# A change to a kernel

A Trainium2 kernel in raw Bass. Each change is traced through the code before it is run; then its result is given, and at the end why.

## The inputs

From the reference program:

~~~python
D_MODEL = 1024
BATCH = 1
SEQ = 512
DEPTH = 2
PLE_DIM = 256
N_EVEN = (DEPTH + 1) // 2
N_ODD = DEPTH // 2
A_WIDTH = D_MODEL // 2
A_GROUPS = 4
A_GROUP_DIM = A_WIDTH // A_GROUPS
A_CHUNK = 128
B_HEADS = 4
B_HEAD_DIM = (D_MODEL // 2) // B_HEADS
B_WIDTH = B_HEADS * B_HEAD_DIM
B_CONV = 4
B_CHUNK = 64
C_HEADS = 8
C_HEAD_DIM = D_MODEL // (2 * C_HEADS)
C_VALUE_DIM = 2 * C_HEAD_DIM
Q_BLOCK = 128
D_FF = 4 * D_MODEL
EVEN_IN = 2 * A_WIDTH + 4 * B_WIDTH + 2 * B_HEADS
NORM_EPS = 1e-6
RES_SCALE = 0.5
CHUNK = 64
CONV_DIM = D_MODEL // 2
CONV_WIDTH = 3
HG_HEADS = 4
HG_DK = 128
HG_DV = (D_MODEL // 2) // HG_HEADS
HG_FDIM = HG_HEADS * HG_DK
HG_WIDTH = HG_HEADS * HG_DV
SB_HEADS = 16
SB_HEAD_DIM = D_MODEL // SB_HEADS
SB_WIDTH = SB_HEADS * SB_HEAD_DIM
D_FF_2 = 4 * D_MODEL
N_EVEN_2 = (DEPTH + 1) // 2
N_ODD_2 = DEPTH // 2
AB_IN = 3 * CONV_DIM + 2 * HG_FDIM + 2 * HG_WIDTH
AB_MIX = CONV_DIM + HG_WIDTH
EPS = 1e-6
_drawn_inputs = setup_inputs
def setup_inputs(seed=0):
    out = dict(first_inputs(seed))
    for name, value in second_inputs(seed + 1).items():
        if name != "x":
            out[name + "_2"] = value
    return out
def setup_inputs(seed=0):
    import zlib
    import numpy as np
    out = dict(_drawn_inputs(seed))
    spreads = {}
    factors = {'gmlp_v_gain': 3.249,
     'attn_q_gain': 2.854,
     'attn_k_gain': 3.046,
     'ln_ple': 4.688,
     'norm_mix_2': 6.713,
     'norm_mlp_2': 46.01,
     'hg_norm_2': 200.0,
     'lb_logits_2': 8.0,
     'q_norm_2': 200.0,
     'k_norm_2': 200.0,
     'w_qkv_2': 8.0,
     'w_out_c_2': 8.0}
    for name, (base, spread) in spreads.items():
        noise = np.random.default_rng([zlib.crc32(name.encode()), seed]).standard_normal(out[name].shape)
        drawn = base * np.exp(spread * noise) if base else spread * noise
        out[name] = __import__('jax').numpy.asarray(drawn.astype(out[name].dtype))
    for name, factor in factors.items():
        out[name] = (out[name] * factor).astype(out[name].dtype)
    return out
~~~

## The kernel

This version passes the check below. Parts that the changes do not touch are left out, as marked.

~~~python
import math
from contextlib import ExitStack
import concourse.bass as bass
from concourse import mybir
F32 = mybir.dt.float32
F32R = mybir.dt.float32r
I32 = mybir.dt.int32
U32 = mybir.dt.uint32
ALU = mybir.AluOpType
ACT = mybir.ActivationFunctionType
AX_X = mybir.AxisListType.X
P = 128
T = 512
NT = T // P
D = 1024
ND = D // P
# ... lines 17 to 22 left out
class Steps:
    def __init__(self, sem, names, first=0):
        self.sem, self.names, self.n, self.first = sem, list(names), 0, first
        assert len(set(self.names)) == len(self.names)
    def __call__(self, name):
        assert self.names[self.n % len(self.names)] == name, (self.names[self.n % len(self.names)], name)
        self.n += 1
        return self.sem, 1
    def at(self, unit, name):
        return self.sem, (unit - self.first) * len(self.names) + self.names.index(name) + 1
    def before(self, unit):
        return self.sem, unit * len(self.names)
def vector_rows():
    rows, at = [], 0
# ... lines 37 to 49 left out
def program(nc: bass.Bass, dram, out, upto="end"):
    rows, col, n_tables = vector_rows()
    ctx = ExitStack()
    with ctx:
        def sb(name, shape, dt=F32):
            return ctx.enter_context(nc.sbuf_tensor(name, shape, dt))
        def sem(name):
            return ctx.enter_context(nc.semaphore(name))
# ... lines 58 to 62 left out
        w_raw = sb("w_raw", [P, 4, ND, P])
        w_hi = sb("w_hi", [P, 4, ND, P], F32R)
        w_lo = sb("w_lo", [P, 4, ND, P], F32R)
# ... lines 66 to 68 left out
        ident = sb("ident", [P, P])
        ones = sb("ones", [P, P])
# ... lines 71 to 74 left out
        ident_r = sb("ident_r", [P, P], F32R)
# ... lines 76 to 80 left out
        small = sb("small", [P, 96])
# ... lines 82 to 86 left out
        ps = [ctx.enter_context(nc.psum_tensor(f"ps{i}", [P, T], F32)) for i in range(2)]
        pair = [ctx.enter_context(nc.psum_tensor(f"pair{i}", [P, 2, T], F32)) for i in range(3)]
        ps += [pair[i // 2][:, i % 2, :] for i in range(6)]
        w_load = [sem(f"w_load{s}") for s in range(4)]
        w_cut_hi = sem("w_cut_hi")
        w_ready = sem("w_ready")
        mm_done = sem("mm_done")
        bank_free = [sem(f"bank_free{j}") for j in range(4)]
        phase_end = {e: sem(f"phase_end_{e}") for e in ("pe", "act", "dve")}
        def loaded(q, j):
            return w_load[j], 16 * q + 16
        def ready(q, j):
            return w_ready, 4 * q + j + 1
        def done(q, j):
            return mm_done, 4 * q + j + 1
        def freed(q, j):
            return bank_free[j], q + 1
# ... lines 104 to 116 left out
        quads, n_quads = {}, 0
# ... lines 118 to 140 left out
        out_sent = sem("out_sent")
# ... lines 142 to 164 left out
        def blocks(a):
            return a.rearrange("p (b t) -> p b t", t=P)
        def over_blocks(mask):
            return mask.unsqueeze(1).to_broadcast([P, NT, P])
# ... lines 169 to 224 left out
        def weight_chunk(sp, q, j, src):
            if not (isinstance(q, int) and q == 0):
                sp.wait_ge(*ready(q - 1, j))
            sp.dma_start(w_raw[:, j, :, :], src.rearrange("(k p) n -> p k n", p=P)).then_inc(w_load[j], 16)
        def half_chunk(sp, q, j, src):
            sp.wait_ge(*ready(q - 1, j))
            sp.dma_start(w_raw[:, j, :, :].rearrange("p (k n) c -> p k (n c)", n=2),
                         src.rearrange("(k p) m -> p k m", p=P)).then_inc(w_load[j], 16)
# ... lines 233 to 263 left out
        def mlp_stream(sp, i, quarter):
            w1, w2 = mlp_w[i]
            for n in range(16):
# ... lines 267 to 269 left out
                else:
                    weight_chunk(sp, q, n % 4, w2[bass.ds(quarter * 1024, 1024), (n - 8) * P:(n - 7) * P])
        def with_ada(i, quarter):
            return i < 2 and quarter is not LAST_QUARTER
# ... lines 274 to 276 left out
            return range(8 + 8 * (n - 8) // 6, 8 + 8 * (n - 7) // 6) if n < 14 else range(0)
        def ada_load_one(queue, layer, quarter, m):
            part, k = divmod(m, ND)
            queue.wait_ge(ada_read, 16 * quarter + (48 * layer + m + 1))
            src = dram["ada_w_2"][layer][k * P:(k + 1) * P, bass.ds(quarter * 2 * D + part * D, D)]
            queue.dma_start(ada_w[:, m % 4, :], src).then_inc(ada_load[m % 4], 16)
# ... lines 283 to 288 stand in the diff
        def cut_hi(q, j):
            for k in HALVES:
                last = nc.gpsimd.tensor_scalar(w_hi[:, j, k, :], w_raw[:, j, k, :], 1.0, 1.0, ALU.mult, ALU.mult)
            last.then_inc(w_cut_hi, 1)
        def cut_lo(pool, q, j):
            pool.wait_ge(w_cut_hi, 4 * q + j + 1)
            for k in QUARTERS:
                last = nc.gpsimd.tensor_tensor(w_lo[:, j, k, :], w_raw[:, j, k, :], w_hi[:, j, k, :].bitcast(F32),
                                               ALU.subtract)
            last.then_inc(w_ready, 1)
        def slot_free():
            nc.gpsimd.tensor_tensor(slot_mark[:, 0:1], slot_mark[:, 1:2], slot_mark[:, 1:2], ALU.subtract)
# ... lines 301 to 307 stand in the diff
            with pool.Fori(1, n_quads) as q:
                for j in range(4):
                    pool.wait_ge(*loaded(q, j))
                    pool.wait_ge(*done(q - 1, j))
                    slot_free()
                    cut_hi(q, j)
                    cut_lo(pool, q, j)
        def dense(pe, q, j, hi, lo, rhs_ready=None, ks=range(ND), wide=False, apart=None):
            if ks[0] == 0:
# ... lines 317 to 319 left out
                elif j >= 2 and not wide:
                    pe.wait_ge(bank_free[j - 2], q + 1)
                elif not (isinstance(q, int) and q == 0):
                    if j < 2:
                        pe.wait_ge(bank_free[j + 2], q)
                    if wide:
                        pe.wait_ge(bank_free[j], q)
# ... lines 327 to 335 left out
        def dense_pair(pe, first, second, hi, lo, rhs_ready, wide=False, within=None, ahead=None, lag=3):
# ... lines 337 to 346 left out
        consts_ready = sem("consts_ready")
# ... lines 348 to 350 left out
        y_half = [sem("y_half0"), sem("y_half1")]
        y_turned, first_hi, first_lo = sem("y_turned"), sem("first_hi"), sem("first_lo")
# ... lines 353 to 362 left out
        def small_loads():
# ... lines 364 to 370 left out
            loads.append((lam_in[:, :, :], dram["diff_lambda"].to_broadcast([P, 4, 64])))
            loads.append((gates_b[:, 0:4], dram["gdn_a_log"].to_broadcast([P, 4])))
            loads.append((gates_b[:, 4:8], dram["gdn_dt_bias"].to_broadcast([P, 4])))
            loads.append((gmlp_ws[:, :, :], dram["gmlp_ws"][0].rearrange("g t s -> t g s")))
            loads.append((gmlp_bs[:, :, :], dram["gmlp_bs"].to_broadcast([P, 4, P])))
            loads.append((gates_w[:, :, :], dram["w_in_e"][0].rearrange("(k p) n -> p k n", p=P)[:, :, 3072:3080]))
            return loads
        BY_ACT = 11
        def load_small(queue, some):
            with nc.allow_non_contiguous_dma(reason="eight columns of w_in_e"):
                for dst, src in some:
                    queue.dma_start(dst, src).then_inc(small_load, 16)
# ... lines 383 to 393 stand in the diff
        rows_in_table = [max(at + n - t * P for _, at, n in rows if at // P == t) for t in range(n_tables)]
        n_small = 16 * (len(rows) + 4 + 6 - 1)
        def setup_gpsimd():
            nc.gpsimd.iota(idx[:, :], [[1, P]], base=0, channel_multiplier=-1,
                           allow_small_or_imprecise_dtypes=True).then_inc(iota_done, 1)
            nc.gpsimd.iota(s_idx, [[0, P]], base=0, channel_multiplier=1).then_inc(iota_done, 1)
            nc.gpsimd.iota(t_idx, [[1, P]], base=0, channel_multiplier=0).then_inc(iota_done, 1)
# ... lines 401 to 408 stand in the diff
                nc.scalar.activation(tt[:, 0:2, :].rearrange("p a t -> p (a t)"), x_in[:, b, :], ACT.Square,
                                     accum_out=squares_sum[:, b:b + 1]).then_inc(*token("sq"))
                act.wait_ge(*token.at(b, "sq"))
                nc.scalar.activation(token_ln[:, b:b + 1], squares_sum[:, b:b + 1], ACT.Ln, scale=1.0 / D, bias=eps_col
                                     ).then_inc(*token("ln"))
# ... lines 414 to 419 stand in the diff
                nc.scalar.activation(x_hi[:, k, :], ps[2 + k % 4][:, :], ACT.Identity, scale=vt[:, k:k + 1]
                                     ).then_inc(first_hi, 1)
        def small_exps(act):
            act.wait_ge(for_act, 1)
            nc.scalar.activation(small[:, 40:42], small[:, 38:40], ACT.Exp).then_inc(acted, 1)
# ... lines 425 to 442 stand in the diff
                r = rows_in_table[t]
                last = nc.tensor.transpose(ps[4][:, t * P:t * P + r], table_in[0:r, t, :], ident[0:r, 0:r])
            last.then_inc(table_turned, 1)
            for g in range(4):
                last = nc.tensor.transpose(ps[5][:, g * P:(g + 1) * P], gmlp_ws[:, g, :], ident[:, :])
            last.then_inc(ws_turned, 1)
        def raw_turn(pe, r):
            b, half = divmod(r, 2)
            if r:
                pe.wait_ge(raw_copied, r)
            for n in range(4):
                last = nc.tensor.transpose(ps[7][:, n * P:(n + 1) * P], x_in[:, b, (4 * half + n) * P:(4 * half + n + 1) * P],
                                           ident[:, :])
            last.then_inc(raw_turned, 1)
        def raw_copy(v, r):
            b, half = divmod(r, 2)
            v.wait_ge(raw_turned, r + 1)
            nc.vector.tensor_copy(h[:, 4 * half:4 * half + 4, b * P:(b + 1) * P], blocks(ps[7][:, :])).then_inc(raw_copied, 1)
        def ada_sum(pe, layer, quarter, part):
            pe.wait_ge(ada_summed, 2 * quarter + (6 * layer + part + 1))
# ... lines 463 to 466 left out
        def ada_product(v, layer, quarter, m):
            part, k = divmod(m, ND)
            acc, w = ada_acc[:, part, :], ada_w[:, m % 4, :]
            v.wait_ge(ada_load[m % 4], 64 * quarter + (192 * layer + 16 * (m // 4 + 1)))
            if k:
                v.wait_ge(ada_read, 16 * quarter + (4 + 48 * layer + m))
                ins = nc.vector.scalar_tensor_tensor(out=acc, in0=w, scalar=c_silu[:, k:k + 1], in1=acc,
                                                     op0=ALU.mult, op1=ALU.add)
            else:
                v.wait_ge(ada_turned, 2 * quarter + (6 * layer + part + 1))
                ins = nc.vector.tensor_scalar(acc, w, c_silu[:, 0:1], None, ALU.mult)
            ins.then_inc(ada_read, 1)
            if k == ND - 1:
                v.wait_ge(ada_read, 16 * quarter + (4 + 48 * layer + m + 1))
                nc.vector.tensor_copy(small[:, 36:37], ones[:, 0:1]).then_inc(ada_summed, 1)
        def ada_finish(v, layer):
            v.wait_ge(ada_turned, 6 * layer + 8)
            at = 48 * layer
            nc.vector.tensor_tensor(mod[:, at:at + 48], ps[6][:, 0:48], vt[:, col["ada_b_2"] + at:col["ada_b_2"] + at + 48],
                                    ALU.add).then_inc(mod_ready, 1)
# ... lines 487 to 492 left out
        def link(ins):
            chain[0] += 1
            ins.then_inc(setup_dve, 1)
            nc.vector.wait_ge(setup_dve, chain[0])
        def setup_vector(v):
            link(nc.vector.memset(ones[:, :], 1.0))
            link(nc.vector.memset(small[:, :], 0.0))
            link(nc.vector.memset(eps_col, EPS))
            v.wait_ge(iota_done, 3)
            link(nc.vector.tensor_scalar(ident[:, :], idx[:, :], 0.0, None, ALU.is_equal))
            nc.vector.tensor_copy(small[:, 33:34], ones[:, 0:1]).then_inc(consts_ready, 1)
# ... lines 504 to 509 stand in the diff
            nc.vector.tensor_copy(vt[:, 0:ND], ps[6][:, 0:ND]).then_inc(gain_ready, 1)
            v.wait_ge(gain_ready, 1)
            for b in range(NT):
                v.wait_ge(*token.at(b, "rs"))
                for half in range(2):
                    s = slice(half * T, half * T + T)
                    nc.vector.tensor_scalar(y[:, b, s], x_in[:, b, s], token_rs[:, b:b + 1], None, ALU.mult
                                            ).then_inc(y_half[half], 1)
            for k in range(ND):
                v.wait_ge(first_hi, k + 1)
                nc.vector.scalar_tensor_tensor(out=x_lo[:, k, :], in0=ps[2 + k % 4][:, :], scalar=vt[:, k:k + 1],
                                               in1=x_hi[:, k, :].bitcast(F32), op0=ALU.mult, op1=ALU.subtract
                                               ).then_inc(first_lo, 1)
# ... lines 523 to 547 left out
        def small_first(v):
# ... lines 549 to 551 left out
            nc.vector.tensor_copy(small[:, 34:35], ones[:, 0:1]).then_inc(for_act, 1)
# ... lines 553 to 557 left out
            nc.vector.tensor_copy(small[:, 35:36], ones[:, 0:1]).then_inc(for_act, 1)
# ... lines 559 to 604 left out
        def norm_add(v, i, k):
# ... lines 606 to 608 left out
            nc.vector.tensor_tensor(rb[:, 1, :], rb[:, 1, :], squares(i, k), ALU.add).then_inc(*norm_dve(f"acc{k}"))
        def norm_add_last(v, i):
            if i in RAW_INTO:
                v.wait_ge(*norm_act.at(i, "sq6"))
                v.wait_ge(*norm_dve.at(i, "acc5"))
                nc.vector.tensor_tensor(rb[:, 1, :], rb[:, 1, :], squares(i, ND - 2), ALU.add).then_inc(raw_sum, 1)
# ... lines 615 to 618 left out
                nc.vector.tensor_tensor(rb[:, 1, :], rb[:, 1, :], squares(i, ND - 1), ALU.add).then_inc(raw_sum, 1)
# ... lines 620 to 641 left out
        def norm_tensor(pe, i):
            if i in RAW_INTO:
                pe.wait_ge(raw_sum, 2 * i)
                nc.tensor.matmul(norm_bank(i)[:, :], ones[:, :], rb[:, 1, :], start=True, stop=True).then_inc(*norm_pe("sum"))
# ... lines 646 to 651 left out
            nc.tensor.matmul(norm_bank(i)[:, :], ones[:, :], sq[:, 0, :], start=False, stop=True).then_inc(*norm_pe("sum"))
# ... lines 653 to 670 left out
        def full_low(v, i, k, tiles):
            f = FULL.index(i)
            v.wait_ge(*full_act.at(f, f"hi{k}"))
            nc.vector.scalar_tensor_tensor(out=x_lo[:, k, :], in0=tiles[:, k % 3, :], scalar=norm_gain(i, k)[1],
                                           in1=x_hi[:, k, :].bitcast(F32), op0=ALU.add,
                                           op1=ALU.subtract).then_inc(*full_dve(f"lo{k}"))
# ... lines 677 to 688 left out
        def gate_col(block2_layer, half, n):
            if block2_layer is None:
                return 1.0
            c = 48 * block2_layer + 24 * half + 16 + n
            return mod[:, c:c + 1]
        def add_chunk(v, q, j, n, gate, wide=False):
            v.wait_ge(*done(q, j))
            bank = ps[j] if wide else ps[j % 2]
            nc.vector.scalar_tensor_tensor(out=h[:, n, :], in0=bank[:, :], scalar=gate, in1=h[:, n, :],
                                           op0=ALU.mult, op1=ALU.add).then_inc(bank_free[j], 1)
# ... lines 699 to 708 left out
        def half_part(pe, name, half, n, places, mixed=None):
# ... lines 710 to 712 left out
            for k in places:
                if k == 0:
                    pe.wait_ge(*ready(q, j))
                if k == 0 and in_bank_0(name, half):
                    pe.wait_ge(*(half_added(name, half, n - 1) if n else freed(q - 1, 3)))
                elif k == 0:
                    if n == 0 and half == 0 and name == "out_ab":
                        pe.wait_ge(*freed(q - 1, 1))
                    elif n < 2:
                        pe.wait_ge(*freed(q - 1, 2))
                        pe.wait_ge(*freed(q - 1, 3))
# ... lines 724 to 727 left out
                    if n >= 2 and n % 2:
                        pe.wait_ge(*freed(q, j - 1))
# ... lines 730 to 741 left out
        def add_half(v, name, half, n, gate):
            v.wait_ge(*half_done(name, half, n))
            nc.vector.scalar_tensor_tensor(out=h[:, n, :], in0=half_bank(name, half, n)[:, :], scalar=gate,
                                           in1=h[:, n, :], op0=ALU.mult, op1=ALU.add
                                           ).then_inc(bank_free[n // 2] if n % 2 else out_added, 1)
# ... lines 747 to 781 left out
        def is_last(quarter):
            return quarter is LAST_QUARTER
        def mlp_tensor(pe, i, norm_before):
# ... lines 785 to 788 left out
            for u, q, quarter in mlp_quarters(pe, i, i < 2):
                dense_pair(pe, (q, 0), (q, 1), *inner, normed(norm_before), wide=True, lag=3 if norm_before in RAW_INTO else 1,
                           within=first_sum if isinstance(quarter, int) else None)
                for n in range(2, 8):
                    dense(pe, q + n // 4, n % 4, *inner, wide=True)
                dense_pair(pe, (q + 2, 0), (q + 2, 1), *mid, lambda k: mlp_dve.at(u, f"lo{k}"), wide=True)
# ... lines 795 to 802 stand in the diff
                norm_root(act, norm_before)
            for u, q, quarter in mlp_quarters(act, i):
                def ada_loads(n):
                    if with_ada(i, quarter):
                        for m in ada_pieces_at(n):
                            ada_load_one(act, i, quarter, m)
                ada_loads(0)
                ada_loads(1)
                for n in range(8):
                    act.wait_ge(*freed(q + n // 4, n % 4))
# ... lines 813 to 815 left out
                    act.wait_ge(*mlp_act.at(u, f"square{n}"))
                    nc.scalar.activation(mid_hi[:, n, :], tt[:, n % 3, :], ACT.Copy).then_inc(*mlp_act(f"hi{n}"))
                    ada_loads(n + 2)
                for n in range(10, 14):
                    ada_loads(n)
            if next_norm is not None:
# ... lines 822 to 827 stand in the diff
                v.wait_ge(*norm_act.at(norm_before, "rstd"))
            if i == 0:
                small_last(v)
                for slot in range(4):
                    nc.vector.tensor_copy(small[:, 35:36], ones[:, 0:1]).then_inc(ada_read, 1)
                    v.wait_ge(ada_read, slot + 1)
                for slot in range(2):
                    nc.vector.tensor_copy(small[:, 35:36], ones[:, 0:1]).then_inc(ada_turned, 1)
                    v.wait_ge(ada_turned, slot + 1)
            for u, q, quarter in mlp_quarters(v, i):
                def beside(n):
                    if with_ada(i, quarter):
                        for m in ada_pieces_at(n):
                            ada_product(v, i, quarter, m)
                def rest(n):
                    v.wait_ge(*mlp_act.at(u, f"hi{n}"))
                    nc.vector.tensor_tensor(mid_lo[:, n, :], tt[:, n % 3, :], mid_hi[:, n, :].bitcast(F32),
                                            ALU.subtract).then_inc(*mlp_dve(f"lo{n}"))
                for n in range(8):
                    v.wait_ge(*done(q + n // 4, n % 4))
                    if n >= 2:
                        v.wait_ge(*mlp_act.at(u, f"square{n - 2}"))
                    if norm_before in RAW_INTO:
                        nc.vector.scalar_tensor_tensor(out=relu[:, n % 2, :], in0=ps[n % 4][:, :], scalar=0.0, in1=rs[:, :],
                                                       op0=ALU.max, op1=ALU.mult).then_inc(bank_free[n % 4], 1)
                    else:
                        nc.vector.tensor_scalar(relu[:, n % 2, :], ps[n % 4][:, :], 0.0, None, ALU.max
                                                ).then_inc(bank_free[n % 4], 1)
                    if n:
                        rest(n - 1)
# ... lines 858 to 869 stand in the diff
        p_t = take([2, T])
        ple_gate = take([2, T])
        ple_pe = Steps(sem("ple_pe"), ["p0", "p1"] + [f"proj{n}" for n in range(8)])
        ple_act = Steps(sem("ple_act"), ["p0", "p1"])
        ple_dve = Steps(sem("ple_dve"), [f"mul{n}" for n in range(8)] + ["add"])
        def ple_loads(act, i):
            act.dma_start(ple_w[:, :, :], dram["w_ple_proj"][i].rearrange("(k p) n -> p k n", p=P)).then_inc(ple_load, 16)
            act.dma_start(p_in[:, :, :], dram["p"][i][0].rearrange("(b p) n -> p b n", p=P)).then_inc(ple_load, 16)
        def ple_tensor(pe, i, norm_before):
            q = quads[f"ple{i}"]
            def turned_p():
                pe.wait_ge(ple_load, 32 * i + 32)
                pe.wait_ge(*freed(q - 1, 3))
# ... lines 883 to 900 left out
        def ple_scalar(act, i, norm_before, next_norm):
            for k in range(2):
                act.wait_ge(*ple_pe.at(i, f"p{k}"))
                nc.scalar.activation(p_t[:, k, :], ps[3 + k][:, :], ACT.Copy).then_inc(*ple_act(f"p{k}"))
            norm_root(act, norm_before)
            q = quads[f"ple{i}"]
            for n in range(8):
                act.wait_ge(*freed(q + n // 4, n % 4))
# ... lines 909 to 916 left out
        def ple_vector(v, i, norm_before, next_norm):
            q = quads[f"ple{i}"]
            def logits(n):
                v.wait_ge(*done(q + n // 4, n % 4))
                nc.vector.tensor_tensor(ple_gate[:, n % 2, :], ps[n % 2][:, :], rs[:, :], ALU.mult
                                        ).then_inc(bank_free[n % 4], 1)
# ... lines 923 to 926 left out
            for n in range(8):
# ... lines 928 to 936 left out
                nc.vector.tensor_tensor(h[:, n, :], h[:, n, :], tt[:, n % 3, :], ALU.add).then_inc(ple_add, 1)
# ... lines 938 to 959 left out
        def gmlp_tensor(pe):
            dense_pair(pe, *gmlp_chunks(0), x_hi, x_lo, normed(0), ahead=lambda k: y_turn(pe, k + 4) if k < 4 else None)
            for g in range(4):
# ... lines 963 to 972 left out
                pe.wait_ge(*freed(*gmlp_chunks(g)[1]))
                nc.tensor.matmul(ps[2][:, :], ones[:, :], gm_v, start=True, stop=True).then_inc(*gmlp_pe("mean"))
# ... lines 975 to 978 left out
                nc.tensor.matmul(ps[3][:, :], ones[:, :], sq[:, 0, :], start=True, stop=True).then_inc(*gmlp_pe("var"))
# ... lines 980 to 1011 left out
        def gmlp_scalar(act):
            def front(g):
                for (q, j), bufs in zip(gmlp_chunks(g), (gm_us, gm_vs)):
                    act.wait_ge(*done(q, j))
                    if g >= 2:
                        act.wait_ge(*gmlp_dve.at(g - 2, "us"))
                    nc.scalar.activation(bufs[:, g % 2, :], ps[j % 2][:, :], ACT.Gelu_apprx_tanh
                                         ).then_inc(bank_free[j], 1)
# ... lines 1020 to 1022 left out
            def high(g):
                act.wait_ge(*gmlp_dve.at(g, "us"))
                nc.scalar.activation(m_hi[:, g, :], tt[:, 0, :], ACT.Copy).then_inc(gm_hi, 1)
            front(0)
            for g in range(4):
# ... lines 1028 to 1042 left out
                nc.scalar.activation(gm_nat.rearrange("p b t -> p (b t)"), ps[4][:, :], ACT.Copy).then_inc(*gmlp_act("nat"))
# ... lines 1044 to 1058 left out
        def gmlp_vector(v):
# ... lines 1060 to 1063 left out
            for g in range(4):
                gm_u, gm_v = gm_us[:, g % 2, :], gm_vs[:, g % 2, :]
                v.wait_ge(*freed(*gmlp_chunks(g)[1]))
                v.wait_ge(*gmlp_pe.at(g, "mean"))
                nc.vector.scalar_tensor_tensor(out=gm_xc, in0=ps[2][:, :], scalar=-1.0 / P, in1=gm_v, op0=ALU.mult,
                                               op1=ALU.add).then_inc(*gmlp_dve("xc"))
# ... lines 1070 to 1097 left out
                nc.vector.scalar_tensor_tensor(out=blocks(gm_s), in0=blocks(ps[5][:, :]), scalar=vt[:, c:c + 1],
                                               in1=over_blocks(gmlp_bs[:, g, :]), op0=ALU.mult,
                                               op1=ALU.add).then_inc(*gmlp_dve("s"))
# ... lines 1101 to 1135 left out
        def gates_raw(act):
            act.wait_ge(*gates_pe.at(0, "logits"))
            nc.scalar.activation(ga_raw[0:8, :], ps[6][0:8, :], ACT.Copy).then_inc(*gates_act("raw"))
# ... lines 1139 to 1148 left out
        def gates_first(v):
            v.wait_ge(*gates_pe.at(0, "turn"))
            logits = ps[6][:, 0:32].rearrange("p (b e) -> p b e", e=8)
            nc.vector.tensor_tensor(ga_x, logits[:, :, 4:8], gates_b[:, 4:8].unsqueeze(1).to_broadcast([P, NT, 4]),
                                    ALU.add).then_inc(*gates_dve("x"))
        def gates_rest(v):
# ... lines 1155 to 1157 left out
            nc.vector.scalar_tensor_tensor(out=ga_x, in0=ga_x, scalar=0.0, in1=ga_e, op0=ALU.max,
                                           op1=ALU.add).then_inc(*gates_dve("sp"))
# ... lines 1160 to 1393 left out
        def delta_conv(v, u, i, steps=range(4)):
            x, buf = (("q", dl_q), ("k", dl_k), ("v", dl_v))[i]
            src = ps[i % 2]
            for n in steps:
                t = taps[:, 3 * (3 - n) + i:3 * (3 - n) + i + 1]
                if n == 0:
                    v.wait_ge(*dconv_dve.at(u, "taps"))
                    v.wait_ge(*done(quads["delta"] + u, i))
                    ins = nc.vector.tensor_scalar(buf, src[:, :], t, None, ALU.mult)
                else:
                    v.wait_ge(*dconv_dve.at(u, f"{x}_tap{n - 1}"))
                    ins = nc.vector.scalar_tensor_tensor(out=buf[:, n:T], in0=src[:, 0:T - n], scalar=t,
# ... lines 1406 to 1474 left out
                nc.vector.tensor_tensor(dl_at, ps[4][:, :], dl_dtb, ALU.mult).then_inc(*delta_dve("at"))
# ... lines 1476 to 1547 left out
        class Front:
# ... lines 1549 to 1577 left out
            def parts(self, pe, u, i, half):
# ... lines 1579 to 1584 left out
                x, w, ks = ((("v", u, range(0, 4)), ("v", u, range(4, 8))),
# ... lines 1586 to 2102 left out
        def hgrn_tensor(pe):
# ... lines 2104 to 2142 left out
            for u in range(4):
# ... lines 2144 to 2160 left out
                pe.wait_ge(*freed(*hgrn_chunk(u, "v")))
# ... lines 2162 to 2192 left out
        def hgrn_scalar(act):
            def conv(n):
                if n:
                    act.wait_ge(*conv_dve.at(n - 1, "t"))
                for c, buf in enumerate((cv_b, cv_c)):
                    q, j = conv_chunk(n, c)
                    act.wait_ge(*done(q, j))
                    nc.scalar.activation(buf, ps[j % 2][:, :], ACT.Copy).then_inc(bank_free[j], 1)
            def conv_high(n):
                act.wait_ge(*conv_dve.at(n, "t"))
                nc.scalar.activation(m_hi[:, n, :], tt[:, 0, :], ACT.Copy).then_inc(*conv_act("hi"))
            def gates(u):
                q, j = hgrn_chunk(u, "f")
                act.wait_ge(*done(q, j))
                nc.scalar.activation(hg_f, hgrn_bank(u, "f")[:, :], ACT.Sigmoid).then_inc(bank_free[j], 1)
                q, j = hgrn_chunk(u, "g")
                act.wait_ge(*done(q, j))
# ... lines 2210 to 2216 left out
            def plain(u, x, buf):
                q, j = hgrn_chunk(u, x)
                act.wait_ge(*done(q, j))
                nc.scalar.activation(buf, hgrn_bank(u, x)[:, :], ACT.Copy).then_inc(bank_free[j], 1)
# ... lines 2221 to 2230 left out
            def o_high(u):
                act.wait_ge(*hout_dve.at(u, "o_g"))
                nc.scalar.activation(m_hi[:, 4 + u, :], tt[:, 0, :], ACT.Copy).then_inc(*hout_act("o_hi"))
# ... lines 2234 to 2243 left out
            for u in range(4):
# ... lines 2245 to 2253 left out
                nc.scalar.activation(hg_vn, ps[7][:, :], ACT.Copy).then_inc(*hgrn_act("vn"))
                decay(u, 4)
                act.wait_ge(*hgrn_pe.at(u, "k_turn"))
                nc.scalar.activation(hg_kn, ps[5][:, :], ACT.Copy).then_inc(*hgrn_act("kn"))
# ... lines 2258 to 2269 left out
                nc.scalar.activation(hg_o, ps[2][:, :], ACT.Copy).then_inc(*hout_act("o_raw"))
# ... lines 2271 to 2274 left out
        def hgrn_vector(v):
            nc.vector.memset(hg_reset, 1.0).then_inc(hg_reset_done, 1)
            v.wait_ge(hg_reset_done, 1)
            nc.vector.memset(blocks(hg_reset)[:, :, 0:1], 0.0).then_inc(hg_reset_done, 1)
            v.wait_ge(hg_reset_done, 2)
            def conv(n):
                q, j = conv_chunk(n, 2)
                v.wait_ge(*done(q, j))
                v.wait_ge(*freed(*conv_chunk(n, 1)))
                nc.vector.tensor_tensor(cv_u, ps[j % 2][:, :], cv_c, ALU.mult).then_inc(bank_free[j], 1)
                v.wait_ge(*freed(q, j))
# ... lines 2286 to 2293 left out
                v.wait_ge(*freed(*conv_chunk(n, 0)))
# ... lines 2295 to 2298 left out
            def forget(u):
                q, j = hgrn_chunk(u, "f")
                v.wait_ge(*freed(q, j))
# ... lines 2302 to 2304 left out
                nc.vector.tensor_scalar(hg_ks[:, u % 2, :], hg_f, -1.0, 1.0, ALU.mult, ALU.add).then_inc(*hfront_dve("k"))
            def gate(u):
# ... lines 2307 to 2309 left out
                nc.vector.tensor_tensor(g, hgrn_bank(u, "g")[:, :], g, ALU.mult).then_inc(bank_free[j], 1)
# ... lines 2311 to 2324 left out
            def joined(u, l):
# ... lines 2326 to 2329 left out
                if l == 0:
                    v.wait_ge(*freed(*hgrn_chunk(u, "q")))
# ... lines 2332 to 2346 left out
            def gated(u):
# ... lines 2348 to 2352 left out
                v.wait_ge(*freed(*hgrn_chunk(u, "g")))
# ... lines 2354 to 2367 left out
            for u in range(4):
# ... lines 2369 to 2418 left out
                for b in (1, 2):
                    s, last_token = slice(b * P, (b + 1) * P), (b + 1) * P - 1
                    v.wait_ge(*hgrn_dve.at(u, f"s{b - 1}"))
                    nc.vector.scalar_tensor_tensor(out=hg_s[:, b, :], in0=hg_s[:, b - 1, :],
                                                   scalar=hg_eb[:, last_token:last_token + 1], in1=ps[7][:, s],
                                                   op0=ALU.mult, op1=ALU.add).then_inc(*hgrn_dve(f"s{b}"))
# ... lines 2425 to 2433 left out
        def project(name, next_norm, mixed, layer2=None, last_sum=None):
            return (lambda e: project_tensor(e, name, mixed, last_sum), lambda e: project_scalar(e, name, next_norm),
                    lambda e: project_vector(e, name, layer2, next_norm))
        def mlp(i, norm_before, next_norm, layer2=None):
# ... lines 2438 to 2450 left out
        plan = [("", (opening(setup_tensor, gmlp_tensor), opening(setup_scalar, gmlp_scalar),
                      opening(setup_vector, gmlp_vector)))]
        if has("delta"):
            plan += [("loose", (delta_tensor, delta_scalar, delta_vector))]
# ... lines 2455 to 2462 left out
            plan += [("loose", (attn_tensor, attn_scalar, attn_vector))]
# ... lines 2464 to 2470 left out
        if has("conv"):
            plan += [("loose", norm(6)), ("loose", (hgrn_tensor, hgrn_scalar, hgrn_vector))]
        if has("out_ab"):
            plan += [("loose", project("out_ab", 7, mixed_by(hout_dve, 4), 0,
                                       last_sum=lambda pe: hgrn_summed(pe, 3)))]
        if has("mlp2"):
            plan += [("loose", norm(7)), ("loose", mlp(2, 7, 8, 0))]
        if has("stick"):
            plan += [("loose", norm(8)), ("loose", (stick_tensor, stick_scalar, stick_vector))]
        if has("out_c"):
            plan += [("loose", project("out_c", 9, lambda k: (st_lo, k + 1), 1))]
        if has("mlp3"):
# ... lines 2483 to 2511 stand in the diff
            setup_sync(sp)
            stream(sp)
            finish_sync(sp)
        @block.gpsimd
        def _(pool):
# ... lines 2517 to 2519 left out
        def _(pe):
            ph = Phases(pe, "pe")
            for fence, phase in plan:
# ... lines 2523 to 2527 left out
        def _(act):
# ... lines 2529 to 2535 left out
        def _(v):
# ... lines 2537 to 2547 left out
def kernel(**inputs):
# ... lines 2549 to 2553 left out
    arrays, dram = {}, {}
    for name in _INS:
        a = _np.ascontiguousarray(inputs[name])
        arrays[f"in_{name}_dram"] = a
        dram[name] = nc.dram_tensor(f"in_{name}_dram", a.shape, _mybir.dt.from_np(a.dtype), kind="ExternalInput").ap()
# ... lines 2559 to 2562 left out
~~~

## The check

Each version is built for the chip and then run in the instruction-level simulator with its race detector on. The run must end, and the outputs must be finite and agree with the reference within bounds. A version can fail by a data race, a semaphore race, a deadlock, NaN or inf, wrong values, a read of memory that it has not written, or a refusal by the build. The simulator fills memory that was never written with NaN and refuses most reads of bytes that still belong to an earlier tile. The race detector takes semaphore waits and drains, with what follows from them, as order. Queue order serves between TensorE's matmuls and transposes, except in the row-tile case below; on another engine it does not order a compute instruction's write after an earlier compute instruction's read, whatever the distance. It also counts as data races, when nothing orders them, two engines on one PSUM bank and 32-partition quadrant, reads included; two matmuls from different row tiles of one tiling mode into one bank and quadrant; and two Pool instructions in which different Q7 cores both read or both write the same 16 partitions, the cores being counted from each operand's start partition. A wait on an engine's compute instruction covers its earlier compute instructions. Most reads of SBUF or PSUM bytes last written under another tensor's name are refused, padding included.

## Change 1, to the kernel above

~~~diff
--- before.py
+++ after.py
@@ -283,6 +283,7 @@
         def gmlp_weight(sp, c):
             weight_chunk(sp, quads["gmlp"] + c // 4, c % 4,
                          dram["w_in_e"][0][:, bass.ds((c % 2) * 512 + (c // 2) * P, P)])
+        first_half, first_cut = sem("first_half"), sem("first_cut")
         slot_mark, slot_marked = sb("slot_mark", [P, 2]), sem("slot_marked")
         HALVES = [slice(k, k + 4) for k in range(0, ND, 4)]
         QUARTERS = [slice(k, k + 2) for k in range(0, ND, 2)]
@@ -301,7 +302,19 @@
         def cut_stream(pool):
             nc.gpsimd.memset(slot_mark[:, 1:2], 0.0).then_inc(slot_marked, 1)
             pool.wait_ge(slot_marked, 1)
-            for j in range(4):
+            pool.wait_ge(first_half, 16)
+            nc.gpsimd.tensor_scalar(w_hi[:, 0, 0:4, :], w_raw[:, 0, 0:4, :], 1.0, 1.0, ALU.mult, ALU.mult).then_inc(first_cut, 1)
+            pool.wait_ge(first_cut, 1)
+            for k in QUARTERS[0:2]:
+                nc.gpsimd.tensor_tensor(w_lo[:, 0, k, :], w_raw[:, 0, k, :], w_hi[:, 0, k, :].bitcast(F32), ALU.subtract)
+            pool.wait_ge(*loaded(0, 0))
+            nc.gpsimd.tensor_scalar(w_hi[:, 0, 4:8, :], w_raw[:, 0, 4:8, :], 1.0, 1.0, ALU.mult, ALU.mult).then_inc(w_cut_hi, 1)
+            pool.wait_ge(w_cut_hi, 1)
+            for k in QUARTERS[2:4]:
+                last = nc.gpsimd.tensor_tensor(w_lo[:, 0, k, :], w_raw[:, 0, k, :], w_hi[:, 0, k, :].bitcast(F32),
+                                               ALU.subtract)
+            last.then_inc(w_ready, 1)
+            for j in range(1, 4):
                 pool.wait_ge(*loaded(0, j))
                 cut_hi(0, j)
                 cut_lo(pool, 0, j)
@@ -383,11 +396,15 @@
         def setup_sync(sp):
             def x_rows(b):
                 sp.dma_start(x_in[:, b, :], dram["x"][0][b * P:(b + 1) * P, :]).then_inc(x_block[b], 16)
+            def first_weight(ks, landed):
+                sp.dma_start(w_raw[:, 0, ks, :],
+                             dram["w_in_e"][0][:, 0:P].rearrange("(k p) n -> p k n", p=P)[:, ks, :]).then_inc(landed, 16)
             x_rows(0)
             x_rows(1)
-            gmlp_weight(sp, 0)
+            first_weight(HALVES[0], first_half)
             x_rows(2)
             x_rows(3)
+            first_weight(HALVES[1], w_load[0])
             for c in range(1, 4):
                 gmlp_weight(sp, c)
             load_small(sp, small_loads()[BY_ACT:])
@@ -401,8 +418,8 @@
         def setup_scalar(act):
             gain, *others = small_loads()[:BY_ACT]
             act.dma_start(*gain).then_inc(gain_load, 16)
-            load_small(act, others)
             exp_and_ln()
+            load_small(act, others[:5])
             act.wait_ge(consts_ready, 1)
             for b in range(NT):
                 act.wait_ge(x_block[b], 16)
@@ -414,6 +431,9 @@
                 act.wait_ge(*token.at(b, "ln"))
                 nc.scalar.activation(token_rs[:, b:b + 1], token_ln[:, b:b + 1], ACT.Exp, scale=-0.5
                                      ).then_inc(*token("rs"))
+                if b == 1:
+                    load_small(act, others[5:8])
+            load_small(act, others[8:])
             act.wait_ge(gain_ready, 1)
             for k in range(ND):
                 act.wait_ge(y_turned, k + 1)
@@ -425,18 +445,28 @@
             act.wait_ge(for_act, 2)
             nc.scalar.activation(small[:, 56:68], small[:, 44:56], ACT.Exp).then_inc(acted, 1)
         def y_turn(pe, n):
-            pe.wait_ge(y_half[n // 4], NT)
-            if n >= 4:
-                pe.wait_ge(first_lo, n - 3)
+            pe.wait_ge(y_half[1], NT)
+            pe.wait_ge(first_lo, n - 3)
             for b in range(NT):
                 last = nc.tensor.transpose(ps[2 + n % 4][:, b * P:(b + 1) * P], y[:, b, n * P:(n + 1) * P], ident[:, :])
             last.then_inc(y_turned, 1)
         def setup_tensor(pe):
+            def unread_passes(n):
+                for _ in range(n):
+                    nc.tensor.matmul(blocks(ps[1][:, :]), ident_r[:, :], over_blocks(ident_r[:, :]), start=True, stop=True)
             pe.wait_ge(consts_ready, 1)
             pe.wait_ge(gain_load, 16)
             nc.tensor.transpose(ps[6][:, 0:ND], table_in[0:ND, 0, :], ident[0:ND, 0:ND]).then_inc(gain_turned, 1)
-            for n in range(4):
-                y_turn(pe, n)
+            pe.wait_ge(consts_ready, 2)
+            unread_passes(16)
+            for b in range(NT):
+                if b > 1:
+                    unread_passes(4)
+                pe.wait_ge(y_half[0], b + 1)
+                for n in range(4):
+                    last = nc.tensor.transpose(ps[2 + n][:, b * P:(b + 1) * P], y[:, b, n * P:(n + 1) * P], ident[:, :])
+                    if b == NT - 1:
+                        last.then_inc(y_turned, 1)
         def tables_turned(pe):
             pe.wait_ge(small_load, n_small)
             for t in range(n_tables):
@@ -504,6 +534,7 @@
             link(nc.vector.tensor_scalar(upper[:, :], idx[:, :], 0.0, None, ALU.is_ge))
             link(nc.vector.tensor_scalar(upper_s[:, :], idx[:, :], 0.0, None, ALU.is_gt))
             link(nc.vector.tensor_copy(ident_r[:, :], ident[:, :]))
+            nc.vector.tensor_copy(small[:, 33:34], ones[:, 0:1]).then_inc(consts_ready, 1)
             link(nc.vector.tensor_scalar(barred[:, :], upper[:, :], -BIG, None, ALU.mult))
             link(nc.vector.tensor_scalar(lower_s[:, :], idx[:, :], 0.0, None, ALU.is_lt))
             v.wait_ge(gain_turned, 1)
@@ -795,8 +826,12 @@
                 for n in range(1, 8):
                     if n > 1:
                         dense(pe, q + 2 + n // 4, n % 4, *mid, wide=True)
+                    if i == 3 and is_last(quarter) and 1 <= n <= 5:
+                        finish_turn(pe, n - 1)
                     if with_ada(i, quarter) and n in (1, 6):
                         ada_sum(pe, i, quarter, n // 4)
+            if i == 3:
+                finish_tensor(pe)
         def mlp_scalar(act, i, norm_before, next_norm):
             mid_hi, _ = mlp_tiles(i)[1]
             if norm_before in RAW_INTO:
@@ -822,6 +857,10 @@
                 for n in range(8):
                     act.wait_ge(*freed(q + 2 + n // 4, n % 4))
                     norm_square(act, next_norm, n)
+            else:
+                for n in range(7):
+                    finish_take(act, n)
+                finish_scalar(act)
         def mlp_vector(v, i, layer2, norm_before, next_norm):
             mid_hi, mid_lo = mlp_tiles(i)[1]
             if norm_before in RAW_INTO:
@@ -858,12 +897,17 @@
                     beside(n)
                 rest(7)
                 for n in range(8):
-                    add_chunk(v, q + 2 + n // 4, n % 4, n, gate_col(layer2, 1, n), wide=True)
+                    if i == 3 and is_last(quarter):
+                        finish_add(v, q + 2 + n // 4, n % 4, n, gate_col(layer2, 1, n))
+                    else:
+                        add_chunk(v, q + 2 + n // 4, n % 4, n, gate_col(layer2, 1, n), wide=True)
                     beside(8 + n)
                     if is_last(quarter) and next_norm is not None:
                         norm_add_behind(v, next_norm, n)
                 if is_last(quarter) and i < 2:
                     ada_finish(v, i)
+                if is_last(quarter) and i == 3:
+                    finish_vector(v)
         arena_at[0] = 0
         ple_w = take([2, D])
         p_in = take([NT, 256])
@@ -2483,29 +2527,58 @@
             plan += [("loose", norm(9)), ("loose", mlp(3, 9, None, 1))]
         arena_at[0] = 0
         out_rows = take([NT, D])
-        fin_pe = Steps(sem("fin_pe"), [f"b{i}" for i in range(8)])
-        fin_act = Steps(sem("fin_act"), [f"b{i}" for i in range(8)])
+        FIN_STEPS = [f"n{n}" for n in range(7)]
+        last_bank = [ps[7], ps[4]]
+        FIN_HALVES = [slice(0, 2), slice(2, 4)]
+        fin_pe, fin_act = Steps(sem("fin_pe"), FIN_STEPS), Steps(sem("fin_act"), FIN_STEPS)
+        last_added, last_turned, last_taken = sem("last_added"), sem("last_turned"), sem("last_taken")
+        out_blocks = out[0].rearrange("(b p) d -> p b d", p=P)
+        def finish_add(v, q, j, n, gate):
+            v.wait_ge(*done(q, j))
+            for s in [slice(0, T)] if n < 7 else [slice(0, T // 2), slice(T // 2, T)]:
+                ins = nc.vector.scalar_tensor_tensor(out=h[:, n, s], in0=ps[j][:, s], scalar=gate, in1=h[:, n, s],
+                                                     op0=ALU.mult, op1=ALU.add)
+                if n < 7:
+                    ins.then_inc(bank_free[j], 1)
+                else:
+                    ins.then_inc(last_added, 1)
+        def finish_turn(pe, n):
+            pe.wait_ge(*freed(quads["mlp3"] + 14 + n // 4, n % 4))
+            if n >= 4:
+                pe.wait_ge(*fin_act.at(0, f"n{n - 4}"))
+            for b in range(NT):
+                last = nc.tensor.transpose(ps[4 + n % 4][:, b * P:(b + 1) * P], h[:, n, b * P:(b + 1) * P], ident[:, :])
+            last.then_inc(*fin_pe(f"n{n}"))
+        def finish_take(act, n):
+            act.wait_ge(*fin_pe.at(0, f"n{n}"))
+            nc.scalar.activation(out_rows[:, :, n * P:(n + 1) * P], blocks(ps[4 + n % 4][:, :]), ACT.Copy
+                                 ).then_inc(*fin_act(f"n{n}"))
         def finish_tensor(pe):
-            for i in range(8):
-                b, half = divmod(i, 2)
-                if i >= 2:
-                    pe.wait_ge(*fin_act.at(0, f"b{i - 2}"))
-                for n in range(4):
-                    last = nc.tensor.transpose(ps[2 + i % 2][:, n * P:(n + 1) * P],
-                                               h[:, 4 * half + n, b * P:(b + 1) * P], ident[:, :])
-                last.then_inc(*fin_pe(f"b{i}"))
+            finish_turn(pe, 5)
+            finish_turn(pe, 6)
+            pe.wait_ge(*fin_act.at(0, "n4"))
+            for i, half in enumerate(FIN_HALVES):
+                pe.wait_ge(last_added, i + 1)
+                for b in range(half.start, half.stop):
+                    last = nc.tensor.transpose(last_bank[i][:, b * P:(b + 1) * P], h[:, 7, b * P:(b + 1) * P], ident[:, :])
+                last.then_inc(last_turned, 1)
         def finish_scalar(act):
-            for i in range(8):
-                b, half = divmod(i, 2)
-                act.wait_ge(*fin_pe.at(0, f"b{i}"))
-                nc.scalar.activation(out_rows[:, b, half * T:(half + 1) * T], ps[2 + i % 2][:, :],
-                                     ACT.Copy).then_inc(*fin_act(f"b{i}"))
+            act.wait_ge(last_taken, 2)
+            act.dma_start(out_blocks[:, FIN_HALVES[1], 7 * P:D], out_rows[:, FIN_HALVES[1], 7 * P:D]).then_inc(out_sent, 16)
+        def finish_vector(v):
+            for i, half in enumerate(FIN_HALVES):
+                v.wait_ge(last_turned, i + 1)
+                nc.vector.tensor_copy(out_rows[:, half, 7 * P:D], blocks(last_bank[i])[:, half, :]).then_inc(last_taken, 1)
         def finish_sync(sp):
-            for b in range(NT):
-                sp.wait_ge(*fin_act.at(0, f"b{2 * b + 1}"))
-                sp.dma_start(out[0][b * P:(b + 1) * P, :], out_rows[:, b, :]).then_inc(out_sent, 16)
-            sp.wait_ge(out_sent, 16 * NT)
-        plan += [("", (finish_tensor, finish_scalar, None))]
+            for n in (0, 2, 4):
+                sp.wait_ge(*fin_act.at(0, f"n{n + 1}"))
+                s = slice(n * P, (n + 2) * P)
+                sp.dma_start(out_blocks[:, :, s], out_rows[:, :, s]).then_inc(out_sent, 16)
+            sp.wait_ge(*fin_act.at(0, "n6"))
+            sp.dma_start(out_blocks[:, :, 6 * P:7 * P], out_rows[:, :, 6 * P:7 * P]).then_inc(out_sent, 16)
+            sp.wait_ge(last_taken, 1)
+            sp.dma_start(out_blocks[:, FIN_HALVES[0], 7 * P:D], out_rows[:, FIN_HALVES[0], 7 * P:D]).then_inc(out_sent, 16)
+            sp.wait_ge(out_sent, 16 * 6)
         block = ctx.enter_context(nc.Block())
         @block.sync
         def _(sp):
~~~

### Trace

1. Hunks in order.
 - `first_half`, `first_cut`: two new semaphores.
 - `cut_stream`: chunk 0 is cut in two halves (`w_raw`, `w_hi`, `w_lo` slot 0; `w_cut_hi`, `w_ready`); the loop now starts at j=1.
 - `setup_sync`: chunk 0 is loaded by two DMAs, on `first_half` and `w_load[0]`.
 - `setup_scalar`: small loads are issued in groups `[:5]`, `[5:8]`, `[8:]`; `exp_and_ln()` moves earlier.
 - `y_turn` keeps only n>=4; `setup_tensor` turns the first half block by block into ps[2..5] and adds `unread_passes` into ps[1].
 - `setup_vector`: second increment of `consts_ready`.
 - `mlp_tensor`, `mlp_scalar`, `mlp_vector`: for i=3 the finish moves inside, on ps[4..7], `out_rows`, `h`.
 - Finish: new `fin_*` steps, `last_added`, `last_turned`, `last_taken`, six output DMAs, and no separate last phase.

2. Chunk 0 loads. `gmlp_weight(sp, 0)` took columns (0%2)*512+0 = 0:128; `first_weight` takes `[:, 0:P]`, the same, with k slices 0:4 and 4:8. `loaded(0, 0)` is `w_load[0]` at 16, reached only by the second half; the first half has its own semaphore, so no shared count can be met early. Pool waits for `first_half` at 16 before the first read. Every later `loaded(q, 0)` = 16q+16 keeps its count.

3. Chunk 0 cuts. `first_cut` at 1 orders `w_hi[0:4]` before the two subtractions; `w_cut_hi` at 1 orders `w_hi[4:8]` before the other two. The last subtraction lifts `w_ready` to 1 = `ready(0, 0)`. The first two subtractions carry no increment; are they covered for the PE's read and for the refill of `w_raw` slot 0? A wait on a Pool compute instruction covers its earlier compute instructions, so `ready(0, 0)` covers both halves. For j=1 `cut_lo` awaits `w_cut_hi` at 2: one from slot 0, one from `cut_hi(0, 1)`. All operands start at partition 0, so each Q7 core keeps its own 16 partitions.

4. Small loads. `small_loads()[:11]` gives the gain and ten others; 5+3+2 = 10. The total for `n_small` is unchanged and `tables_turned` waits for the whole total. The groups sit on ACT between its steps and wait on nothing. `exp_and_ln()` stood before `consts_ready` already; its body is left out.

5. `consts_ready`. The first increment follows `ident`, the second follows `link(... ident_r ...)`. Both copies write `small[:, 33:34]`; is the second write ordered after the first? The `link` instructions between wait on later DVE completions, which cover the first copy. `act.wait_ge(consts_ready, 1)` is met by the first increment, in sequence from one engine. At 2, `ident_r` is complete.

6. `unread_passes`. Output `blocks(ps[1])` is [128, 4, 128], 512 fp32, one bank. Stationary is `ident_r`; moving is `ident_r` repeated four times by step 0; both F32R in SBUF. Each has start and stop. Does ps[1] collide with a reader? The readers in `setup_scalar` and `setup_vector` use ps[2..5] and ps[6]; the first ps[1] readers wait on `done`, after PE products that queue behind these passes. TensorE matmuls complete in program order, by the Trainium skill's page "TensorE: Matmul & The Clock Gate". Leftover values matter only if the first product of chunk 1 lacks start; that line of `dense` is left out, but the earlier kernel also could not rely on PSUM never written.

7. First-half transposes. For b=0 the wait is `y_half[0]` at 1, lifted by DVE after `y[:, 0, 0:512]`; n=0..3 read columns 0:512. The middle trip b=2 waits for 3, after four passes; b=3 waits for 4 and increments `y_turned` for n=0,1,2,3, to 1..4. ACT's k waits for `y_turned` k+1, so bank 2+k is complete, all four blocks. While ACT reads ps[2], PE may write ps[3], another bank. `y_turn(4)` rewrites ps[2] after `first_lo` 1, which itself follows `first_hi` 1, so both readers are past. `y_half[1]` at 4 covers the second half of `y`. Every transpose still has its producer wait.

8. PE in the last quarter of mlp 3. `dense_pair` makes chunks 0 and 1 of quad base+14. At n=1 `finish_turn(0)` waits for `freed(quads["mlp3"] + 14, 0)`; DVE's `finish_add` 0 gives that after `done`. At n=2 chunk 2 is computed, then turn 1 waits for chunk 1's add. At n=5 chunk 5 has been issued and turn 4 waits for quad base+15, bank 0, chunk 4, plus `fin_act` n0. ACT reaches `finish_take(0)` after its quarter loop, which needs only the first eight chunks. No cycle appears. Trip counts rest on `mlp_quarters`, left out; `is_last(quarter)` already gates `norm_add_behind` on DVE, so the marker exists there, while PE's call passes a third argument whose effect is unseen.

9. Banks. Wide chunks use ps[0..3]; turns use 4,5,6,7,4,5,6. Turn 4 waits for take 0, turn 5 for take 1, turn 6 for take 2. `last_bank` is ps[7] (take 3) and ps[4] (take 4); `pe.wait_ge(*fin_act.at(0, "n4"))` covers both. DVE reads ps[7] after `last_turned` 1 while PE writes ps[4] and ACT may read ps[5] or ps[6]: distinct banks. `ada_sum` on ps[6] is for i<2 only. Norm 9's bank was consumed before `rs`.

10. Chunk 7. DVE adds tokens 0:256, then 256:512, lifting `last_added` to 1, then 2; PE turns blocks 0,1, then 2,3 of `h[:, 7, :]`. `bank_free[3]` loses its last increment; does anyone await it? `finish_turn` reaches only n=6, and no dense chunk follows. The DVE queue ends with `finish_vector`, after both adds, so `last_turned` can arrive.

11. `out_rows` lies at the start of the arena, formerly behind the "" fence. Does an early take overwrite live bytes? Take 0 follows PE's turn 0, hence every PE instruction of out_c and earlier, and DVE's first final add. `relu` is read by ACT's squares and `tt` by DVE's `rest`; both finish before chunk 0 can. `mid_hi` and `mid_lo` are still read, by chunks 2..7. Where `mlp_tiles(3)[1]` lives is left out; nothing printed puts it in the arena. This stays an unproved point, not a found fault.

12. Outputs. `fin_act` n1, n3, n5 release columns 0:256, 256:512, 512:768; n6 releases 768:896; `last_taken` 1 releases blocks 0,1 of 896:1024 from SP and 2 releases blocks 2,3 from ACT. All 1024 columns are written once. SP issues five DMAs and ACT one: 96 = `16 * 6`. The only wait is for the full total, which no partial set of increments meets. Source writers are ACT or DVE under the matching waits.

13. Builder names. `Steps` order n0..n6 matches PE's calls (0..4 in the loop, then 5, 6) and ACT's. ps[4..7] are slices, so `blocks(last_bank[i])` has a tensor view to rearrange. The finish functions are defined after `mlp_*` in the same scope, before the blocks run. ACT's `else` branch needs `next_norm` None only for i=3; the printed mlp calls agree, those of mlp 0 and 1 are left out.

14. Weighing. No fault is established. The riskiest new access is `out_rows` written during the last chunks; PE's turn, awaited through `fin_pe`, orders it behind all earlier PE instructions, but not behind those chunks' reads of the mid tiles, whose place is hidden. The next is the reuse of ps[7] and ps[4], closed by the `fin_act` n4 wait. The forecast is a pass.

Verdict before the run: it passes the check (chance of passing: 80 in 100).

### Result

The version passed the check. It also gave the right result on a Trainium2 chip.

## Why change 1 passed

A near version failed with a data race:

~~~text
PsumBankConflict: PSUM bank conflict (core 0): DVE READ(pair2) and the earlier PE WRITE(pair2) both use PSUM bank 7, partitions 0-31, and nothing orders them: the earlier instruction is PE instruction #11354 and engine DVE is only synchronized with PE instructions through #11352.
Prior Instruction I-12698 :  PE Matmult out=[dt.float32@pair2_set+896:[[1024, 128], [1, 128]]] in=[dt.float32@ident_set:[[128, 128], [1, 128]], dt.float32@h_set+3968:[[4096, 128], [1, 128]]] start_tensor_calc=True stop_tensor_calc=True is_transpose=True tile_size=(128, 128) tile_position=(0, 0)  update:S[last_turned]++1
[cut]
~~~

From that version to this one (the hunks that bear on the fault; 4 others are left out):

~~~diff
--- before.py
+++ after.py
@@ -2524,4 +2529,5 @@
         out_rows = take([NT, D])
         FIN_STEPS = [f"n{n}" for n in range(7)]
+        last_bank = [ps[7], ps[4]]
         FIN_HALVES = [slice(0, 2), slice(2, 4)]
         fin_pe, fin_act = Steps(sem("fin_pe"), FIN_STEPS), Steps(sem("fin_act"), FIN_STEPS)
@@ -2551,9 +2557,9 @@
             finish_turn(pe, 5)
             finish_turn(pe, 6)
-            pe.wait_ge(*fin_act.at(0, "n3"))
+            pe.wait_ge(*fin_act.at(0, "n4"))
             for i, half in enumerate(FIN_HALVES):
                 pe.wait_ge(last_added, i + 1)
                 for b in range(half.start, half.stop):
-                    last = nc.tensor.transpose(ps[7][:, b * P:(b + 1) * P], h[:, 7, b * P:(b + 1) * P], ident[:, :])
+                    last = nc.tensor.transpose(last_bank[i][:, b * P:(b + 1) * P], h[:, 7, b * P:(b + 1) * P], ident[:, :])
                 last.then_inc(last_turned, 1)
         def finish_scalar(act):
@@ -2563,5 +2569,5 @@
             for i, half in enumerate(FIN_HALVES):
                 v.wait_ge(last_turned, i + 1)
-                nc.vector.tensor_copy(out_rows[:, half, 7 * P:D], blocks(ps[7][:, :])[:, half, :]).then_inc(last_taken, 1)
+                nc.vector.tensor_copy(out_rows[:, half, 7 * P:D], blocks(last_bank[i])[:, half, :]).then_inc(last_taken, 1)
         def finish_sync(sp):
             for n in (0, 2, 4):
~~~

The tightest place is the end of the output, where PE turns `h[:, 7, :]` in two halves while DVE copies the half already turned. `last_bank = [ps[7], ps[4]]` keeps it right. After `last_turned` reaches 1, DVE copies from `ps[7]`; PE, held only by `last_added` 2, writes `ps[4]`, another bank. The wait on `fin_act` "n4" puts both writes after ACT's takes 3 and 4 from those banks.

The near version turned both halves into `ps[7]` and waited for "n3". Its message shows this: `pair2_set+896` is 512 + 384, block 3 of `ps[7]`, and `h_set+3968` is 7 * 512 + 384, block 3 of chunk 7. That write, #11354, raises `last_turned`; DVE was synchronized only through #11352, likely block 1's transpose. The reader is then likely the first `tensor_copy`. Its columns are disjoint from the write's, yet the bank is the same.

The rule, from the message and the Trainium skill's PSUM page: two engines may not use one bank and 32-partition quadrant unordered, even at different addresses. The page reports real collisions on trn2; no chip run of the near version is shown. Four hunks of the diff between the two versions are left out, but the named pair needs only the shared bank.

The trace in hindsight. The forecast was right. Step 9 decided it: "DVE reads ps[7] after `last_turned` 1 while PE writes ps[4]", with ACT on `ps[5]` or `ps[6]`. Recounted, turn n uses bank 4 + n % 4, so takes 3 and 4 use `ps[7]` and `ps[4]`; "n4" covers both.

Step 14's "n4" wait covers only ACT's earlier reads; the separate banks of step 9 keep DVE and PE apart.

Doubts rested on left-out lines: step 6 (first product of chunk 1), step 8 (`mlp_quarters`), step 11 (place of the mid tiles), step 13 (other mlp calls). The pass shows no checker fault from them here; the correct chip result agrees.

To carry over. When a PSUM tile is split so that one engine drains the first part while TensorE fills the second, check that the parts lie in different banks or 32-partition quadrants, or that a wait orders them; disjoint columns of one bank and quadrant do not suffice. Check too that each reused bank's previous reader is awaited.
